# A change to a kernel

A Trainium2 kernel in raw Bass. Each change is traced through the code before it is run; then its result is given, and at the end why.

## The inputs

From the reference program:

~~~python
D_MODEL = 1024
BATCH = 1
SEQ = 512
DEPTH = 1
N_META = 16
D_MIX = D_MODEL
D_SC = D_MIX // 2
D_CF = D_MIX - D_SC
N_GROUPS_SC = 8
N_GROUPS_CF = 8
SC_WIDTH = 3
CF_WIDTH = 31
D_IN = 3 * D_SC + 2 * D_CF
PEER_HEADS = 8
PEER_N_KEYS = 128
PEER_N_EXPERTS = PEER_N_KEYS * PEER_N_KEYS
PEER_D_KEY = 256
PEER_D_HALF = PEER_D_KEY // 2
PEER_TOPK = 16
PEER_CHUNK = 256
EPS = 1e-6
FFN_HIDDEN = 2816
FFN_RESIDUAL_WEIGHT = 0.5
MLA_HEADS = 8
MLA_NOPE_DIM = 64
MLA_ROPE_DIM = 32
MLA_V_DIM = 64
Q_LORA_RANK = 192
KV_LORA_RANK = 128
ROPE_THETA = 10000.0
MAX_POS_OFFSET = 1024
FOX_HEADS = 8
FOX_HEAD_DIM = 64
FOX_WIDTH = FOX_HEADS * FOX_HEAD_DIM
FOX_BF_MIN = 1.0
FOX_BF_MAX = 6.0
MLA_WIDTH = MLA_HEADS * MLA_V_DIM
Q_BLOCK = 128
RMS_EPS = 1e-6
IN_SPLIT_SIZES = (Q_LORA_RANK, KV_LORA_RANK, MLA_ROPE_DIM,
                  FOX_WIDTH, FOX_WIDTH, FOX_WIDTH, FOX_HEADS,
                  D_MODEL, D_MODEL)
IN_WIDTH = sum(IN_SPLIT_SIZES)
_drawn_inputs = setup_inputs
def setup_inputs(seed=0):
    out = dict(first_inputs(seed))
    for name, value in second_inputs(seed + 1).items():
        if name != "x":
            out[name + "_2"] = value
    return out
def setup_inputs(seed=0):
    import zlib
    import numpy as np
    out = dict(_drawn_inputs(seed))
    spreads = {}
    factors = {'cf_ln_b': 2.936,
     'out_norm_g_sc': 3.05,
     'out_norm_g_cf': 2.974,
     'norm_ffn_g': 2.762,
     'ffn1_norm_2': 6.613,
     'mix_norm_2': 8.0,
     'mla_q_lat_norm_2': 8.0,
     'mla_kv_lat_norm_2': 8.0,
     'mla_q_nope_gain_2': 8.0,
     'mla_q_rope_gain_2': 8.0,
     'mla_k_nope_gain_2': 8.0,
     'mla_k_rope_gain_2': 8.0,
     'fox_q_gain_2': 8.0,
     'fox_k_gain_2': 8.0,
     'b_gate_2': 38.303,
     'ffn2_norm_2': 19.834}
    for name, (base, spread) in spreads.items():
        noise = np.random.default_rng([zlib.crc32(name.encode()), seed]).standard_normal(out[name].shape)
        drawn = base * np.exp(spread * noise) if base else spread * noise
        out[name] = __import__('jax').numpy.asarray(drawn.astype(out[name].dtype))
    for name, factor in factors.items():
        out[name] = (out[name] * factor).astype(out[name].dtype)
    return out
~~~

## The kernel

This version passes the check below. Parts that the changes do not touch are left out, as marked.

~~~python
from contextlib import ExitStack
import numpy as np
import concourse.bass as bass
from concourse import mybir
P = 128
F = mybir.dt.float32
U = mybir.dt.uint32
I32 = mybir.dt.int32
R = mybir.dt.float32r
BF = mybir.dt.bfloat16
ALU = mybir.AluOpType
ACT = mybir.ActivationFunctionType
# ... lines 13 to 35 left out
CHUNKS = {}
# ... lines 37 to 47 left out
TILE0_TOKENS, REST = 144, 384
FIRST_LOADS = ([(("cf", i), "pair", 3 + i) for i in range(4)] + [(("sc", i), "pair", i) for i in range(3)]
# ... lines 50 to 56 stand in the diff
def is_split(key):
    return key[0] in SPLIT_LATE and key[2] == "B"
# ... lines 59 to 85 left out
SLOTS = 16
# ... lines 87 to 92 left out
TOP_ROW = {r: row + (4 if row < 128 else 6) for r, row in ROUTE_ROW.items()}
PERM_ROW = {r: TOP_ROW[r] + 3 for r in range(1, 16)}
BACK_ROW = {r: TOP_ROW[r] + 5 for r in range(1, 16)}
# ... lines 96 to 107 stand in the diff
        self.bank, self.before, self.nth, self.after, self.when = bank, before, nth, after, when
class Plan:
    def __init__(self):
        self.fills, self.outs, self.at, self.uses, self.clock = [0] * 8, [0] * 8, 0, {}, 0.0
    def add(self, stage, banks, us=0.0, told=True):
        each = us if isinstance(us, tuple) else (us,) * len(banks)
        n = sum(1 for k in self.uses if k[0] == stage)
        for j, b in enumerate(banks):
            self.fills[b] += told
            self.outs[b] += 1
            self.clock += each[j]
            self.uses[stage, n + j] = Use(b, self.outs[b] - 1, self.fills[b], self.outs[b], self.clock)
# ... lines 120 to 127 left out
def plan_banks():
# ... lines 129 to 140 left out
    for c in range(8):
        p.add("q1", [0])
        p.add("S1", [0])
        if c == 5:
            p.add("ms", [0])
# ... lines 146 to 152 stand in the diff
    p.add("ysc", ring + [6, 7])
# ... lines 154 to 239 left out
class Paced:
    def __init__(self, steps):
        self.steps, self.due = steps, next(steps)
    def until(self, us):
        while self.due is not None and self.due <= us:
            self.due = next(self.steps, None)
def program(nc, x, meta, wts, uv, rows, cols, pos, ident, tri, mask, out):
    with ExitStack() as ctx:
        def sb(name, shape, dt=F):
            return ctx.enter_context(nc.sbuf_tensor(name, shape, dt))
        def sem(name):
            return ctx.enter_context(nc.semaphore(name))
        B = plan_banks().uses
        bank = [ctx.enter_context(nc.psum_tensor(f"bank{i}", [P, 512], F)) for i in range(8)]
        full = [sem(f"bank{i}_full") for i in range(8)]
# ... lines 255 to 259 left out
        idt = sb("idt", [P, P])
# ... lines 261 to 276 left out
        def row(name):
# ... lines 278 to 297 left out
        sq_wide, rt_wide, silu_cf = sem("wide_squared"), sem("wide_root"), sem("cf_silu")
# ... lines 299 to 305 stand in the diff
        yt_hi, mt_sum, mt_hi = sem("mixer_rounded"), sem("branches_added"), sem("branches_rounded")
        pairs_in = [sem(f"pair_landed{i}") for i in range(NPAIR)]
        dotted, diagd, v_used = sem("dotted"), sem("diag_made"), sem("v_used")
        routed, topped, expd = sem("routed"), sem("top_found"), sem("gates_exp")
        g_step = sem("gate_sum_inverted")
        gated, curved, weighed = sem("gates_ready"), sem("act_gelu"), sem("weighed")
# ... lines 312 to 329 left out
        MISC, CHAIN, PAIR = 2048, 3584, RAW - 2048 * NPAIR
# ... lines 331 to 337 left out
        YT0 = ar("yt0", CHAIN + 11264, 1024).rearrange("p (k t) -> p k t", k=8)
        tmp0 = [ar(f"factor0{i}", CHAIN + 12288 + 144 * i, 144) for i in range(2)]
        wide0 = [ar(f"wide0{i}", a, 512) for i, a in enumerate((CHAIN + 8192, CHAIN + 9472))]
# ... lines 341 to 343 left out
        XTR = ar("xt_rest", CHAIN + 5120, 8 * REST).rearrange("p (k t) -> p k t", k=8)
# ... lines 345 to 354 left out
        HN = [ar(f"hn{t}", a, 1024) for t, a in enumerate((CHAIN + 10240, CHAIN + 10240, 0, 1024))]
        HD = [[ar(f"hd{t}{j}", a + 1024 * j, 1024) for j in range(2)] for t, a in enumerate((CHAIN, S0))]
        HT = ar("ht", CHAIN + 4096, 4096).rearrange("p (t k n) -> p t k n", t=4, k=8)
# ... lines 358 to 373 left out
        gat = scratch("gat", 16 * SLOTS).rearrange("p (b n) -> p b n", b=SLOTS)
        idx = scratch("idx", 16 * SLOTS, U).rearrange("p (b n) -> p b n", b=SLOTS)
# ... lines 376 to 417 left out
        FTS = {"1": [FT2[0], ar("ft_early", LAYER + 10752, 8 * HALF, R).rearrange("p (k t) -> p k t", k=8)], "m": FT2, "2": parted("ft_late", CHAIN, CHAIN + 2048, 8)}
# ... lines 419 to 428 left out
        id2, ixf = kr_at[:, 0:64], [kr2_at[:, 16 * i:16 * i + 16] for i in range(2)]
# ... lines 430 to 437 left out
        def halves_of(s, k, kt, sl, n=2048):
# ... lines 439 to 450 left out
        def filled(e, stage, n):
            b = B[stage, n]
            e.wait_ge(full[b.bank], b.nth)
            return bank[b.bank], outs[b.bank]
        def taken(e, stage, n):
            b = B[stage, n]
            e.wait_ge(outs[b.bank], b.after)
# ... lines 458 to 475 left out
        def loads(e):
            def chunk(c):
# ... lines 478 to 487 left out
                at_ = CHUNKS[c.key[0]][0] + c.key[1]
                e.dma_start(wbufs[c.slot][:, 0:c.n], wts[at_, :, 0:c.n]).then_inc(w_in[c.slot], 16)
            def first(n):
# ... lines 491 to 530 left out
        def products(e):
            def mm(o, a, b, start, stop):
                return e.matmul(o, a, b, start=start, stop=stop)
# ... lines 534 to 537 left out
            def fresh(stage, n):
                b = B[stage, n]
                if b.before:
                    e.wait_ge(outs[b.bank], b.before)
                return bank[b.bank], full[b.bank]
# ... lines 543 to 561 left out
            def tile0_in(n):
# ... lines 563 to 566 left out
                for j in range(2):
                    for kt in range(8):
                        ins = mm(o[:, j * (b_ - a):(j + 1) * (b_ - a)], w[:, kt, j * P:(j + 1) * P], XT0[:, kt, a:b_],
                                 kt == 0, kt == 7)
                ins.then_inc(done, 1)
            def ring_weights(key, k):
# ... lines 573 to 589 stand in the diff
                    for ct in range(4):
                        ins = mm(o[:, m:m + 1], src[:, ct * P:(ct + 1) * P], onest[:, 0:1], ct == 0, ct == 3)
                ins.then_inc(done, 1)
            def colsum(stage, i, srcs, n):
                o, done = fresh(stage, i)
                for ct in range(4):
                    ins = mm(o[:, 0:n], onest[:], srcs[ct], ct == 0, ct == 3)
                ins.then_inc(done, 1)
            def y_out(stage, n, w, lhs, k0):
                o, done = fresh(stage, n)
# ... lines 600 to 639 stand in the diff
            for n in range(2):
                taken(e, "norm0", 2 + n)
            tile0_in(0)
            for n in range(1, 10):
# ... lines 644 to 695 stand in the diff
                for n in range(6):
                    yield SC_OUT[n]
# ... lines 698 to 708 stand in the diff
                yield VAR
                e.wait_ge(sq_wide, 10)
                colsum("var", 1, wide_var, REST)
                def cf_out(t):
# ... lines 713 to 717 left out
                    e.wait_ge(sq_wide, 10 + t)
# ... lines 719 to 722 left out
                turned_rows("hn", "hn", 1, HN[1])
                yield from cf_out(3)
                yield from call(0)
                yield 107
# ... lines 727 to 734 stand in the diff
                h, a, b_ = CALLS[c]
                n = (b_ - a) * P
                yield CALL_ROW[c]
# ... lines 738 to 740 left out
                w = ring_weights(("wr", h), 8)
# ... lines 742 to 751 stand in the diff
                    for t in range(b_ - a):
                        ins = mm(o[:, t * P:(t + 1) * P], QT[c % 2][:, s, t * P:(t + 1) * P], kv_[:, 2 * h + s, :], True, True)
# ... lines 754 to 765 left out
            def add_row(i):
# ... lines 767 to 769 left out
                for h in range(2):
                    if begun:
                        fresh("mix", 2 * t + h)
# ... lines 773 to 779 stand in the diff
                elif i >= HALF and ON_PE[i]:
# ... lines 781 to 788 stand in the diff
                    e.wait_ge(w_in[c.slot], c.landed)
# ... lines 790 to 799 left out
            def rows_times(stage, n0, pieces, lhs, ready=None, width=512, by_tile=0, between=()):
# ... lines 801 to 804 left out
                for m, i in order:
# ... lines 806 to 815 left out
                    if m == len(pieces) - 1:
                        ins.then_inc(full[use[i].bank], 1)
# ... lines 818 to 864 left out
            def ffn(f, p):
# ... lines 866 to 886 left out
                for h in range(2):
                    rows_times(f"down{f}{p}", 2 * h, [((f"d{f}", h * 6 + q, p), 4 if q < 5 else 2) for q in range(6)], hidden,
                               None if h else lambda i, kt: made(kt), by_tile=2 if h and p == "B" else 0,
                               between={(0, 1): lambda: first_columns("mB"), (4, 1): lambda: turned_unscaled("mB", 0, 1)}
# ... lines 891 to 897 left out
            def chain(p):
# ... lines 899 to 903 left out
                rows_times("lat" + p, 0, [(("lat", 0, p), 4), (("lat", 1, p), 4)], ft,
                           None if p == "A" else lambda i, kt: e.wait_ge(ft_lo, 6 if kt < 4 else 7 + i), 360,
                           between={(0, 0): lambda: turned_unscaled("mB", 1, 1)} if p == "B" else ())
# ... lines 907 to 943 left out
                for h in range(2):
                    rows_times("wo" + p, 2 * h, [(("wo", 2 * h, p), 4), (("wo", 2 * h + 1, p), 4)], mt,
                               None if h else lambda i, kt: e.wait_ge(m_add, 8 * nth + kt + 1),
                               by_tile=2 if h and p == "B" else 0,
                               between={(0, 0): lambda: first_columns("2B"), (0, 1): lambda: turned_unscaled("2B", 0, 1)}
# ... lines 949 to 1044 left out
        def vector(e):
# ... lines 1046 to 1048 left out
            def tt(o, a, b, op):
                return e.tensor_tensor(o, a, b, op)
# ... lines 1051 to 1097 left out
            tt(id2, idt[:, 0:64], idt[:, 64:128], ALU.add).then_inc(masks, 1)
# ... lines 1099 to 1135 left out
            e.tensor_copy(zpadr[:, :, 0:2], zpad0[:, :, 144:146]).then_inc(heads_kept, 1)
            convs = [conv(YT0[:, ct, :], zpad0, "sc", 3, ct, 16, P, 5 + ct, sc_done) for ct in range(4)]
# ... lines 1138 to 1154 stand in the diff
            def add_tile(stage, n, t, h, scale=None, after=None):
                o, out_ = filled(e, stage, n)
# ... lines 1157 to 1166 left out
            def spread(i, dst, rate_, n):
# ... lines 1168 to 1170 left out
                tt(dst, dst, rate_.unsqueeze(1).to_broadcast([P, 4, n]), ALU.mult).then_inc(nrm, 1)
            taps = [conv(YTR[:, 4 + ct, :], upadr, "cf", 31, ct, 0, REST, 9 + ct, taps_done) for ct in range(4)]
            def pump(n):
                while n and taps:
                    if next(taps[0], taps) is taps:
                        taps.pop(0)
                    else:
                        n -= 1
            def rest_u(ct):
                o, out_ = filled(e, "R", 2 * ct)
                taken(e, "R", 2 * ct + 1)
                tt(upadr[:, ct, 30:30 + REST], o[:, 0:REST], tmpr[ct % 2], ALU.mult).then_inc(out_, 1)
            def rest_z(ct):
# ... lines 1184 to 1190 stand in the diff
            e.wait_ge(y_rs, 1)
# ... lines 1192 to 1202 stand in the diff
                ga = COLS[gname][0]
# ... lines 1204 to 1219 left out
            def turned_rest(k, i, tmps, qs=(0, 1)):
                for q in qs:
                    hi, lo = (x[:, 4 * q:4 * q + 4, i * P:(i + 1) * P] for x in FTS[k[0]])
                    e.wait_ge(ft_hi, rank(k, i, q) + 1)
                    tt(lo, four(tmps[rank(k, i, q) % len(tmps)]), hi.bitcast(F), ALU.subtract).then_inc(ft_lo, 1)
# ... lines 1225 to 1230 left out
            def hidden_rest(f, c):
                e.wait_ge(h_hi, 22 * (f - 1) + c + 1)
                tt(H2[1][:, c, :], fsg[c % 4], H2[0][:, c, :].bitcast(F), ALU.subtract).then_inc(h_lo, 1)
# ... lines 1234 to 1250 left out
                add_tile(f"down{f}B", 2 * h + i, T0["B"] + i, h, hrs[:, 2 * (f - 1) + i:2 * (f - 1) + i + 1])
# ... lines 1252 to 1320 left out
            heads = [0, 0]
# ... lines 1322 to 1386 left out
            def gate_scaled(c):
                o, out_ = filled(e, "gateB", c)
                taken(e, "ratemB", 0)
                at, first = 0, 2 * c
# ... lines 1391 to 1397 left out
            def attention(p):
                t0, nth = T0[p], NTH[p]
                for n in range(38):
# ... lines 1401 to 1420 left out
                    if p == "B" and n >= 6 and (n - 6) % 8 == 7:
                        r = (n - 6) // 8
                        hi, lo = (x[:, :, r % 2 * P:(r % 2 + 1) * P] for x in (YFT2 if r < 2 else YMT2))
# ... lines 1424 to 1438 left out
            def chain(p):
# ... lines 1440 to 1519 left out
                for c in range(4):
# ... lines 1521 to 1528 left out
                    if c % 2:
# ... lines 1530 to 1537 left out
                        for n in range(4 * (c // 2), 4 * (c // 2) + 4 if p == "B" else 0):
                            e.wait_ge(mt_hi, n + 1)
                            tt(MT2[1][:, n, :], SIG[p][n], MT2[0][:, n, :].bitcast(F), ALU.subtract).then_inc(m_add, 1)
# ... lines 1541 to 1578 left out
            def row_out(t):
                e.wait_ge(n_rs, NORMS["hn"] + t + 1)
# ... lines 1581 to 1589 stand in the diff
                        if i % 16 >= 4:
                            yield i
                            pump(2)
# ... lines 1593 to 1600 left out
                row = 7
                for ct, due in enumerate((14, 19, 28, 34)):
# ... lines 1603 to 1609 left out
                    row = due + 2
                for ct, due in enumerate((40, 41, 47, 49)):
# ... lines 1612 to 1614 left out
                    row = due
# ... lines 1616 to 1670 left out
            def route(n):
# ... lines 1672 to 1682 left out
                tt(cand.rearrange("p (a b) -> p a b", a=16), vals[:, 0, :].unsqueeze(2).to_broadcast([P, 16, 16]),
                   vals[:, 1, :].unsqueeze(1).to_broadcast([P, 16, 16]), ALU.add).then_inc(v_step, vs_.up())
# ... lines 1685 to 1700 left out
                tt(oh, oh, idu.unsqueeze(2).to_broadcast([P, 2, 16, 16]), ALU.mult).then_inc(v_step, vs_.up())
# ... lines 1702 to 1704 left out
                yield
# ... lines 1706 to 1725 stand in the diff
                    for m in range(4):
                        taken(e, "hd", i // 32 + m)
                landed(e, i)
                x_ = HD[i // 128][i % 2] if i < HALF else HN[i // 128]
# ... lines 1730 to 1737 left out
            def mixed_in(t, n):
                used(n)
                for h in range(2):
                    b = B["mix", 2 * t + h]
                    r = resid[:, t, h * 512:(h + 1) * 512]
                    tt(r, bank[b.bank][:], r, ALU.add).then_inc(outs[b.bank], 1)
# ... lines 1744 to 1747 left out
            def final_row(t):
                e.wait_ge(fin_rs, t + 1)
# ... lines 1750 to 1756 stand in the diff
                    if k % 8 == ROUTE_AT[n]:
# ... lines 1758 to 1765 left out
                    for _ in range(STEPS[n]):
# ... lines 1767 to 1773 stand in the diff
                        for h in range(2):
# ... lines 1775 to 1804 left out
        def scalar(e):
            ss = Count()
            def act(o, i, f, **kw):
                return e.activation(o, i, f, **kw)
# ... lines 1809 to 1880 left out
            def gained(dst, gname, ct):
# ... lines 1882 to 1895 stand in the diff
            act(warm, warm, ACT.Silu).then_inc(s_step, ss.up())
            e.wait_ge(nrm, 1)
            for ct in range(4):
                act(YT0[:, 4 + ct, :], YT0[:, 4 + ct, :], ACT.Silu, scale=col("ln_g", ct), bias=col("ln_b", ct)).then_inc(silu_cf, 1)
            filled(e, "ms", 0)
            e.wait_ge(silu_cf, 4)
            act(wide0[1].rearrange("p (c n) -> p c n", c=4), YT0[:, 4:8, :], ACT.Square).then_inc(sq_wide, 1)
            e.wait_ge(sq_wide, 3)
            for ct in range(4):
                gained(YT0[:, 4 + ct, :], "g_cf", ct)
            def rest_gate(ct):
                o, out_ = filled(e, "R", 2 * ct + 1)
                if ct >= 2:
                    taken(e, "R", 2 * ct - 4)
                act(tmpr[ct % 2], o[:, 0:REST], ACT.Sigmoid).then_inc(out_, 1)
            def rest_tap(ct):
                taken(e, "R", 2 * ct)
                e.wait_ge(heads_kept, 1)
                tap(YTR[:, 4 + ct, :], upadr, "cf", 31, ct, col("cf_b", ct), 0, REST)
            def rest_xv(ct):
                o, out_ = filled(e, "R", 8 + 2 * ct)
                taken(e, "R", *((4 + 2 * ct,) if ct < 2 else (8 + 2 * ct - 3,)))
                act(tmpr[ct % 2], o[:, 0:REST], ACT.Copy).then_inc(out_, 1)
            def rest_sc_tap(ct):
# ... lines 1920 to 1927 stand in the diff
                for i in range(2):
# ... lines 1929 to 1942 left out
            def rates_spread(k):
                for i in range(2):
# ... lines 1945 to 1948 left out
                    act(rate_on[i], idt[:], ACT.Copy, scale=nrs[:, c:c + 1]).then_inc(rate_diag, 1)
# ... lines 1950 to 2073 left out
            def chain(p):
# ... lines 2075 to 2193 left out
            def head_q(c):
                o, out_ = filled(e, "q1", c)
                act(QS[c % 2], o[:, 0:256], ACT.Copy).then_inc(out_, 1)
            def head_S(c):
                o, out_ = filled(e, "S1", c)
                act(S[:, 0, 2 * c:2 * c + 2, :], o[:, 0:256].rearrange("p (s n) -> p s n", s=2), ACT.Copy).then_inc(out_, 1)
# ... lines 2200 to 2203 left out
            def row_turned(t):
                for q in range(2):
                    o, out_ = filled(e, "hn", 2 * t + q)
                    act(HT[:, t, 4 * q:4 * q + 4, :], o[:].rearrange("p (j n) -> p j n", j=4), ACT.Copy).then_inc(out_, 1)
            def doubled(t):
                if t:
                    e.wait_ge(routed, 8)
                for j in range(2):
                    for h in range(2):
                        o, out_ = filled(e, "hd", 4 * t + 2 * j + h)
                        act(HD[t][j][:, h * 512:(h + 1) * 512], o[:], ACT.Copy).then_inc(out_, 1)
# ... lines 2215 to 2249 stand in the diff
                for t in range(3):
                    yield 53 + t
                    act(wide_ms[t].rearrange("p (c n) -> p c n", c=4), cubed(YTR[:, 0:4, :], t), ACT.Square).then_inc(sq_wide, 1)
                e.wait_ge(sq_wide, 6)
# ... lines 2254 to 2260 stand in the diff
                for ct in range(4):
                    act(wide_var[ct], YTR[:, 4 + ct, :], ACT.Square).then_inc(sq_wide, 1)
                yield VAR + 3
                taken(e, "var", 1)
# ... lines 2265 to 2271 left out
                for t in range(3):
                    act(wide_ms[t].rearrange("p (c n) -> p c n", c=4), cubed(YTR[:, 4:8, :], t), ACT.Square).then_inc(sq_wide, 1)
                e.wait_ge(sq_wide, 13)
# ... lines 2275 to 2289 left out
                doubled(1)
                for c in range(1, len(CALLS)):
# ... lines 2292 to 2297 stand in the diff
            head_q(1)
            head_S(1)
            def gates(n):
                r = n % SLOTS
                e.wait_ge(topped, n + 1)
                act(sm[:, r, 0:1], gat[:, r, 0:1], ACT.Copy, scale=-1.0).then_inc(s_step, ss.up())
                e.wait_ge(s_step, ss.n)
                act(gat[:, r, :], gat[:, r, :], ACT.Exp, bias=sm[:, r, 0:1], accum_out=sm[:, r, 1:2]).then_inc(expd, 1)
            def final_row(t):
# ... lines 2307 to 2311 left out
                act(HN[t], resid[:, t, :], ACT.Square, accum_out=nss[:, FINAL + t:FINAL + t + 1]).then_inc(fin_sq, 1)
            def weigh(i):
# ... lines 2314 to 2317 left out
                act(c_, a, ACT.Copy, scale=C0).then_inc(curved, 1)
# ... lines 2319 to 2325 stand in the diff
                e.wait_ge(curved, 4 * i + 2)
                act(t_, s_, ACT.Tanh, scale=c_, bias=c_).then_inc(curved, 1)
# ... lines 2328 to 2336 stand in the diff
                    weigh(i)
                    if ON_PE[i]:
# ... lines 2339 to 2343 left out
                        else:
                            act((diag if i < LAST_ON_PE else late_diag)[j], idt[:], ACT.Copy, scale=wgt[:, j:j + 1]).then_inc(diagd, 1)
                    for r, row_ in TOP_ROW.items():
                        if row_ == i:
# ... lines 2348 to 2354 stand in the diff
                        rounded(EARLY)
            first.until(1e9)
# ... lines 2357 to 2364 left out
        def pool(e):
# ... lines 2366 to 2381 left out
            def chain(p):
                t0, nth = T0[p], NTH[p]
                def head_rate(j):
                    e.wait_ge(hn_ms, j + 1)
                    e.tensor_tensor(sm8[(3 * j + 2) % 12], sm8[(3 * j + 1) % 12], mh[:], ALU.pow).then_inc(hn_rs, 1)
                if p == "A":
                    yield from rates("1" + p)
                else:
                    rate("1B", 1)
                yield from rates("m" + p)
                for j, k in enumerate((t0, 4 + t0, 8 + t0)):
                    yield when("fq" + p, 0)
                    e.wait_ge(lat_ms, 3 * nth + j + 1)
                    e.tensor_tensor(qr_[:, k:k + 2], qi_[:, k:k + 2], mh[:, 0:2], ALU.pow).then_inc(lat_rs, 1)
                for j, (which, i) in enumerate((("fq", 0), ("fq", 1), ("fk", 0), ("fk", 1))):
                    yield when(which + p, i) + 3.0
                    head_rate(10 * nth + j)
                for j, n in enumerate((2, 2, 5, 13, 13, 16)):
                    yield when("look" + p, n)
                    head_rate(10 * nth + 4 + j)
                yield from rates("2" + p)
                if p == "A":
                    yield clock(505)
                    rate("1B", 0)
# ... lines 2406 to 2410 left out
            def gates(n):
# ... lines 2412 to 2415 left out
                e.tensor_scalar(gat[:, r, :], gat[:, r, :], sm[:, r, 2:3], 0.5, ALU.mult, ALU.mult).then_inc(gated, 1)
            def rest():
                yield 64
                y_rate("ms", 1, 1, 4)
                for stage, t, due in (("m", 1, 98), ("m", 2, 101), ("s", 1, 103), ("s", 2, 107), ("m", 3, 110), ("s", 3, 115)):
                    yield due
                    if stage == "m":
                        y_rate("mc", t, 4 + t, 5 + t)
                    else:
                        rate("hn", t)
            e.wait_ge(padded, 4)
            gates(0)
            first, between = Paced(chain("A")), Paced(rest())
            for i in range(PAIRS):
                n, k = divmod(i, 16)
                first.until(clock(i - 8))
                between.until(i)
                for r in range(1, SLOTS):
                    if i == TOP_ROW[r] + 5:
# ... lines 2435 to 2441 stand in the diff
                    filled(e, "ysc", i)
# ... lines 2443 to 2448 left out
                e.indirect_dma_start(pair[i % NPAIR], None, uv, bass.IndirectOffsetOnAxis(
                    ap=idx[:, n % SLOTS, k:k + 1], axis=0)).then_inc(pairs_in[i % NPAIR], 16)
# ... lines 2451 to 2479 left out
        kt = -(-block.shape[0] // P)
        dst = w[CHUNKS[name][0] + k]
# ... lines 2482 to 2565 left out
~~~

## The check

Each version is built for the chip and then run in the instruction-level simulator with its race detector on. The run must end, and the outputs must be finite and agree with the reference within bounds. A version can fail by a data race, a semaphore race, a deadlock, NaN or inf, wrong values, a read of memory that it has not written, or a refusal by the build. The simulator fills memory that was never written with NaN and refuses most reads of bytes that still belong to an earlier tile.

## Change 1, to the kernel above

~~~diff
--- before.py
+++ after.py
@@ -50,7 +50,7 @@
                + [(("sc", 3), "raw", 0), (("bg", 0), "raw", 1), (("bg", 1), "raw", 2)]
                + [(("wout", 0), "pair", 0), (("wout", 2), "pair", 1), (("wout", 1), "pair", 2), (("wout", 3), "raw", 0)])
 RAW_BEFORE = [2, 1, 1]
-ORDER = ([(k, 2048) for k in [("wq", 1), ("wq", 2), ("sc", 0), ("sc", 1), ("wq", 3), ("sc", 2), ("sc", 3), ("bg", 0), ("wq", 4),
+ORDER = ([(k, 2048) for k in [("wq", 1), ("wq", 2), ("sc", 0), ("sc", 1), ("sc", 2), ("wq", 3), ("sc", 3), ("bg", 0), ("wq", 4),
                               ("bg", 1), ("wq", 5), ("wout", 0), ("wout", 2), ("wq", 6), ("wq", 7), ("wout", 1), ("wout", 3)]]
          + [(("wr", i), 2048) for i in range(8)] + chain_order("A") + chain_order("B"))
 SPLIT_LATE = ("f1", "d1", "lat", "fqkv", "gate", "br", "wo", "f2", "d2")
@@ -96,12 +96,13 @@
 PE_USES = [i // 2 if i <= HALF else HALF // 2 + sum(ON_PE[HALF:i]) for i in range(PAIRS + 1)]
 ADDED = [max(0, i - HALF - sum(ON_PE[HALF:i])) for i in range(PAIRS + 1)]
 PIECES = [(name, c, j) for name, n in (("cf", 4), ("sc", 4), ("bg", 2)) for c in range(n) for j in range(2)]
-PIECE_ROW = [0, 0, 0, 0, 0, 1, 2, 3, 8, 11, 14, 16, 22, 25, 28, 31, 34, 37, 42, 45]
-Q_ROW = {3: 19, 4: 39, 5: 48, 6: 69, 7: 74}
+PIECE_ROWS = [(1, 1), (1, 3), (3, 3), (5, 5), (9, 9), (11, 11), (13, 15), (15, 17), (17, 19), (23, 25), (25, 27), (29, 29),
+              (31, 33), (35, 35), (39, 41), (43, 43)]
+Q_ROW = {2: 7, 3: 21, 4: 37, 5: 47, 6: 69, 7: 74}
 SC_SQUARES, SC_OUT = 56, [57, 59, 61, 63, 65, 67]
 MEAN, VAR = 80, 84
 CALLS = [(0, 1, 2), (1, 1, NT), (2, 1, NT), (0, 2, NT)] + [(h, 1, NT) for h in range(3, 8)]
-CALL_ROW = [104, 118, 124, 129, 136, 142, 150, 158, 166]
+CALL_ROW = [104, 118, 124, 129, 134, 142, 149, 157, 165]
 CALL_OF = {(h, t): c for c, (h, a, b) in enumerate(CALLS) for t in range(a, b)}
 class Use:
     def __init__(self, bank, before, nth, after, when):
@@ -146,7 +147,7 @@
     p.add("mean", [0])
     p.add("var", [0])
     p.add("mc", [0, 0, 0])
-    p.add("perm", [1] * 16)
+    p.add("perm", [1] * 32)
     p.add("mix", [4, 5], told=False)
     ring = [6, 7, 2, 3]
     p.add("R", ring * 4)
@@ -299,7 +300,6 @@
         cen, nrm, y_rs = sem("cf_centred"), sem("y_scaled"), sem("y_rate")
         y_hi = sem("y_gained")
         sc_done = sem("sc_done")
-        permuted = sem("lists_permuted")
         slots_in = [sem(f"first_landed{i}") for i in range(NPAIR)]
         masks = sem("masks_made")
         ft_hi, ft_lo, h_hi, h_lo = sem("rows_rounded"), sem("rows_split"), sem("hidden_rounded"), sem("hidden_split")
@@ -573,17 +573,20 @@
                 c = W[key]
                 e.wait_ge(w_in[c.slot], c.landed)
                 return wbufs[c.slot][:, 0:c.n].rearrange("p (k n) -> p k n", k=k)
-            def rest_in(n):
+            def rest_in(n, part):
                 name, c, j = PIECES[n]
                 if name == "cf":
                     e.wait_ge(slots_in[3 + c], 16)
                     w = pair[3 + c].rearrange("p (k n) -> p k n", k=8)
                 else:
                     w = ring_weights((name, c), 8)
-                o, done = fresh("R", n)
-                for kt in range(8):
-                    ins = mm(o[:, 0:REST], w[:, kt, j * P:(j + 1) * P], XTR[:, kt, :], kt == 0, kt == 7)
-                ins.then_inc(done, 1)
+                b = B["R", n]
+                if part == 0:
+                    fresh("R", n)
+                for kt in range(4 * part, 4 * part + 4):
+                    ins = mm(bank[b.bank][:, 0:REST], w[:, kt, j * P:(j + 1) * P], XTR[:, kt, :], kt == 0, kt == 7)
+                if part:
+                    ins.then_inc(full[b.bank], 1)
             def mean_squares(stage, n, srcs):
                 o, done = fresh(stage, n)
                 for m, src in enumerate(srcs):
@@ -600,40 +603,41 @@
                 for k in range(4):
                     ins = mm(o[:], lhs(k0 + k), w[:, k, :], k == 0, k == 3)
                 ins.then_inc(done, 1)
-            def head_q(c):
+            def head_q(c, parts=(0, 1)):
                 if c == 0:
                     e.wait_ge(wq0_in, 16)
                     w = wq0.rearrange("p (k n) -> p k n", k=8)
                 else:
                     w = ring_weights(("wq", c), 8)
-                o, done = fresh("q1", c)
-                for s in range(2):
+                b = B["q1", c]
+                for s in parts:
+                    if s == 0:
+                        fresh("q1", c)
                     for kt in range(8):
-                        ins = mm(o[:, s * P:(s + 1) * P], w[:, kt, s * P:(s + 1) * P], HT[:, 0, kt, :], kt == 0, kt == 7)
-                ins.then_inc(done, 1)
+                        ins = mm(bank[b.bank][:, s * P:(s + 1) * P], w[:, kt, s * P:(s + 1) * P], HT[:, 0, kt, :], kt == 0, kt == 7)
+                    if s:
+                        ins.then_inc(full[b.bank], 1)
             def head_S(c):
                 taken(e, "q1", c)
                 o, done = fresh("S1", c)
                 for s in range(2):
                     ins = mm(o[:, s * P:(s + 1) * P], QS[c % 2][:, s * P:(s + 1) * P], kv_[:, 2 * c + s, :], True, True)
                 ins.then_inc(done, 1)
-            def doubled(t):
+            def doubled(t, j):
                 e.wait_ge(n_row, NORMS["hn"] + t + 1)
+                for h in range(2):
+                    o, done = fresh("hd", 4 * t + 2 * j + h)
+                    for c in range(0, P, 64):
+                        ins = mm(o[c:c + 64, :], idt[:, 64 * j:64 * j + 64], HN[t][:, h * 512:(h + 1) * 512], True, True)
+                    ins.then_inc(done, 1)
+            def permute(r, m):
+                e.wait_ge(gated if m else routed, r + 1)
+                src = gat[:, r % SLOTS, :] if m else ixf[r % 2]
+                o, done = fresh("perm", 2 * r + m)
                 for j in range(2):
-                    for h in range(2):
-                        o, done = fresh("hd", 4 * t + 2 * j + h)
-                        for c in range(0, P, 64):
-                            ins = mm(o[c:c + 64, :], idt[:, 64 * j:64 * j + 64], HN[t][:, h * 512:(h + 1) * 512], True, True)
-                        ins.then_inc(done, 1)
-            def permute(r):
-                e.wait_ge(routed, r + 1)
-                e.wait_ge(gated, r + 1)
-                o, done = fresh("perm", r)
-                for m, src in enumerate((ixf[r % 2], gat[:, r % SLOTS, :])):
-                    for j in range(2):
-                        for c in range(0, P, 64):
-                            at_ = 32 * m + 16 * j
-                            ins = mm(o[c:c + 64, at_:at_ + 16], idt[:, 64 * j:64 * j + 64], src, True, True)
+                    for c in range(2):
+                        ins = mm(o[64 * c:64 * c + 64, 8 * j:8 * j + 8], idt[:, 64 * j:64 * j + 64],
+                                 src.rearrange("p (q e) -> p e q", e=2)[:, c, :], True, True)
                 ins.then_inc(done, 1)
             row_in(0)
             row_in(1)
@@ -644,52 +648,57 @@
                 tile0_in(n)
                 if n < 4:
                     row_in(n + 1)
+            for n in (8, 9):
+                taken(e, "norm0", n)
+            rest_in(0, 0)
             e.wait_ge(late_in, 96)
             e.wait_ge(keys_in, 16)
-            taken(e, "norm0", 8)
-            taken(e, "norm0", 9)
-            rest_in(0)
             e.wait_ge(taps_done, 4)
             colsum("mean", 0, [YT0[:, 4 + ct, :] for ct in range(4)], P)
+            rest_in(0, 1)
+            e.wait_ge(sq_wide, 1)
+            colsum("var", 0, [wide0[0][:, ct * P:(ct + 1) * P] for ct in range(4)], P)
             e.wait_ge(y_hi, 4)
             y_out("ysc", 0, first_weights(10).rearrange("p (k n) -> p k n", k=4), lambda k: YT0[:, k, :], 0)
             e.wait_ge(sq_wide, 2)
-            colsum("var", 0, [wide0[0][:, ct * P:(ct + 1) * P] for ct in range(4)], P)
             mean_squares("ms", 0, [wide0[1]])
             y_out("ysc", 1, first_weights(11).rearrange("p (k n) -> p k n", k=4), lambda k: YT0[:, k, :], 0)
-            rest_in(1)
+            e.wait_ge(sq_wide, 3)
+            mean_squares("mc", 0, [wide0[1]])
             e.wait_ge(y_hi, 8)
             y_out("ycf", 0, first_weights(12).rearrange("p (k n) -> p k n", k=4), lambda k: YT0[:, k, :], 4)
             y_out("ycf", 1, first_weights(13).rearrange("p (k n) -> p k n", k=4), lambda k: YT0[:, k, :], 4)
-            e.wait_ge(sq_wide, 3)
-            mean_squares("mc", 0, [wide0[1]])
-            rest_in(2)
+            rest_in(1, 0)
+            rest_in(1, 1)
             turned_rows("hn", "hn", 0, HN[0])
             for n in range(2):
                 taken(e, "hn", n)
             head_q(0)
             head_S(0)
-            doubled(0)
+            for j in range(2):
+                doubled(0, j)
             head_q(1)
             head_S(1)
-            permute(0)
-            head_q(2)
-            head_S(2)
-            rest_in(3)
+            permute(0, 0)
+            rest_in(2, 0)
+            permute(0, 1)
+            rest_in(2, 1)
+            rest_in(3, 0)
+            rest_in(3, 1)
+            def pieces():
+                for n in range(4, 20):
+                    for part in range(2):
+                        yield PIECE_ROWS[n - 4][part]
+                        rest_in(n, part)
+            def heads():
+                for c, row in Q_ROW.items():
+                    yield row
+                    head_q(c, (0,))
+                    yield row + 1
+                    head_q(c, (1,))
+                    yield row + 3
+                    head_S(c)
             def rest():
-                for n in range(4, 20):
-                    for c, row in Q_ROW.items():
-                        if c <= 5 and PIECE_ROW[n - 1] < row <= PIECE_ROW[n]:
-                            yield row
-                            head_q(c)
-                            yield row + 2
-                            head_S(c)
-                    yield PIECE_ROW[n]
-                    rest_in(n)
-                yield Q_ROW[5]
-                head_q(5)
-                yield Q_ROW[5] + 2
-                head_S(5)
                 yield SC_SQUARES
                 e.wait_ge(sq_wide, 6)
                 mean_squares("ms", 1, wide_ms)
@@ -698,11 +707,6 @@
                     e.wait_ge(y_hi, 12)
                     y_out("ysc", 2 + n, ring_weights(("wout", 2 * (n // 3)), 4),
                           lambda k: YTR[:, k, n % 3 * P:(n % 3 + 1) * P], 0)
-                for c in (6, 7):
-                    yield Q_ROW[c]
-                    head_q(c)
-                    yield Q_ROW[c] + 2
-                    head_S(c)
                 yield MEAN
                 e.wait_ge(taps_done, 8)
                 colsum("mean", 1, [YTR[:, 4 + ct, :] for ct in range(4)], REST)
@@ -727,8 +731,9 @@
                 turned_rows("hn", "hn", 2, HN[2])
                 yield 114
                 turned_rows("hn", "hn", 3, HN[3])
-                yield 115
-                doubled(1)
+                for j in range(2):
+                    yield 115 + 2 * j
+                    doubled(1, j)
                 for c in range(1, len(CALLS)):
                     yield from call(c)
             def call(c):
@@ -742,10 +747,12 @@
                 for s in range(2):
                     o, done = fresh("q3", 2 * c + s)
                     for kt in range(8):
+                        if kt % 4 == 0:
+                            yield CALL_ROW[c] + 2 * s + kt // 4
                         ins = mm(o[:, 0:n].rearrange("p (t n) -> p t n", n=P), w[:, kt, s * P:(s + 1) * P], HT[:, a:b_, kt, :],
                                  kt == 0, kt == 7)
                     ins.then_inc(done, 1)
-                yield CALL_ROW[c] + 3
+                yield CALL_ROW[c] + 5
                 for s in range(2):
                     taken(e, "q3", 2 * c + s)
                     o, done = fresh("S3", 2 * c + s)
@@ -773,7 +780,7 @@
                     b = B["mix", 2 * t + h]
                     ins = mm(bank[b.bank][:], (diag if i < LAST_ON_PE else late_diag)[i % 8], pair[i % NPAIR][:, 1024 + h * 512:1536 + h * 512], begun, done)
                 ins.then_inc(v_used, 1)
-            between = Paced(rest())
+            strands = Paced(pieces()), Paced(heads()), Paced(rest())
             for i in range(LAST_ON_PE):
                 if i < HALF and i % 2:
                     add_pair(i - 1)
@@ -781,8 +788,10 @@
                     add_row(i)
                 for r, row in PERM_ROW.items():
                     if row == i:
-                        permute(r)
-                between.until(i)
+                        for m in range(2):
+                            permute(r, m)
+                for strand in strands:
+                    strand.until(i)
             def piece(key, k):
                 c = W[key]
                 if c.s is None:
@@ -1138,17 +1147,18 @@
             for _ in range(2):
                 for g in convs:
                     next(g)
+            def centred(i, dst, n):
+                o, out_ = filled(e, "mean", i)
+                tt(dst, dst, o[:, 0:n].unsqueeze(1).to_broadcast([P, 4, n]), ALU.subtract).then_inc(out_, 1)
             def gated_y(stage, n, cols_, dst, nth, inc=True):
                 o, out_ = filled(e, stage, n)
                 e.wait_ge(sc_done, nth)
                 ins = tt(dst, dst, o[:, cols_], ALU.mult)
                 if inc:
                     ins.then_inc(out_, 1)
+            centred(0, YT0[:, 4:8, :], P)
             for ct in range(4):
                 gated_y("w0", 8 + ct // 2, slice(ct % 2 * P, ct % 2 * P + P), YT0[:, ct, :], ct + 1, ct % 2)
-            def centred(i, dst, n):
-                o, out_ = filled(e, "mean", i)
-                tt(dst, dst, o[:, 0:n].unsqueeze(1).to_broadcast([P, 4, n]), ALU.subtract).then_inc(out_, 1)
             def y_mean(stage, n, a, b_):
                 o, out_ = filled(e, stage, n)
                 ts(yms[:, a:b_], o[:, 0:b_ - a], 1.0, EPS, ALU.mult, ALU.add).then_inc(out_, 1)
@@ -1184,7 +1194,6 @@
                 o, out_ = filled(e, "R", 8 + 2 * ct + 1)
                 taken(e, "R", 8 + 2 * ct)
                 tt(zpadr[:, ct, 2:2 + REST], o[:, 0:REST], tmpr[ct % 2], ALU.mult).then_inc(out_, 1)
-            centred(0, YT0[:, 4:8, :], P)
             variance(0, rstd0, P)
             spread(0, YT0[:, 4:8, :], rstd0, P)
             y_mean("ms", 0, 0, 1)
@@ -1192,11 +1201,9 @@
             e.wait_ge(x_in[0], 16)
             for h in range(2):
                 add_tile("ysc", h, 0, h, yrs[:, 0:1])
-            rest_u(0)
             e.wait_ge(late_in, 96)
             e.tensor_copy(idb[:], idt[:]).then_inc(masks, 1)
             e.tensor_copy(maskb[:], maskf[:]).then_inc(masks, 1)
-            pump(10)
             y_mean("mc", 0, 4, 5)
             def normed_in(k, gname):
                 stage = "norm" + k if k[0] != "m" else "norm_" + k
@@ -1581,9 +1588,9 @@
                 scaled_row(NORMS["hn"] + t, t, HN[t], "g_ffn").then_inc(n_row, 1)
             y_added(0)
             mean_of("hn", 0)
-            pump(2)
             row_out(0)
-            pump(14)
+            rest_u(0)
+            pump(8)
             def rest():
                 def conv_rows(a, b_):
                     for i in range(a, b_):
@@ -1706,20 +1713,14 @@
                 mine()
                 if n < SLOTS:
                     if n >= 2:
-                        taken(e, "perm", n - 2)
+                        taken(e, "perm", 2 * n - 4)
                     stt(ixf[n % 2], ef[:, 0, :], 128.0, ef[:, 1, :], ALU.mult, ALU.add).then_inc(routed, 1)
                 else:
                     stt(idx[:, r, :], ef[:, 0, :], 128.0, ef[:, 1, :], ALU.mult, ALU.add).then_inc(routed, 1)
-            def lists_back(r):
-                o, out_ = filled(e, "perm", r)
-                for m, dst in enumerate((idx, gat)):
-                    for k in range(2):
-                        half_ = slice(64 * k, 64 * k + 64)
-                        src = o[half_, 32 * m:32 * m + 32].rearrange("p (j q e) -> p q j e", j=2, e=2)[:, :, :, k]
-                        ins = e.tensor_copy(dst[half_, r, :].rearrange("p (q j) -> p q j", j=2), src)
-                        if m + k < 2:
-                            ins.then_inc(permuted, 1)
-                ins.then_inc(out_, 1)
+            def lists_back(r, m):
+                o, out_ = filled(e, "perm", 2 * r + m)
+                e.tensor_copy((gat if m else idx)[:, r, :].rearrange("p (q j) -> p q j", j=2),
+                              o[:, 0:16].rearrange("p (j q) -> p q j", j=2)).then_inc(out_, 1)
             def dot(i):
                 b = pair[i % NPAIR]
                 if i in (0, 128):
@@ -1750,7 +1751,8 @@
                 scaled_row(FINAL + t, t, resid[:, t, :], "g_fin").then_inc(x2_done, 1)
             for _ in route(0):
                 pass
-            lists_back(0)
+            for m in range(2):
+                lists_back(0, m)
             first, steps, between = Paced(chain("A")), iter(()), Paced(rest())
             for n in range(32):
                 for k in range(16):
@@ -1767,7 +1769,8 @@
                         next(steps, None)
                     for r, row_ in BACK_ROW.items():
                         if row_ == i:
-                            lists_back(r)
+                            for m in range(2):
+                                lists_back(r, m)
                     between.until(i)
                     if i == HALF + 12:
                         mixed_in(2, i - 1)
@@ -1882,14 +1885,14 @@
                 act(dst, dst, ACT.Copy, scale=col(gname, ct)).then_inc(y_hi, 1)
             def cubed(src, t):
                 return src[:, :, t * P:(t + 1) * P]
+            taken(e, "mean", 0)
+            act(wide0[0].rearrange("p (c n) -> p c n", c=4), YT0[:, 4:8, :], ACT.Square).then_inc(sq_wide, 1)
             for n in (8, 9):
                 taken(e, "w0", n)
             act(wide0[1].rearrange("p (c n) -> p c n", c=4), YT0[:, 0:4, :], ACT.Square).then_inc(sq_wide, 1)
-            e.wait_ge(sq_wide, 1)
+            e.wait_ge(sq_wide, 2)
             for ct in range(4):
                 gained(YT0[:, ct, :], "g_sc", ct)
-            taken(e, "mean", 0)
-            act(wide0[0].rearrange("p (c n) -> p c n", c=4), YT0[:, 4:8, :], ACT.Square).then_inc(sq_wide, 1)
             taken(e, "var", 0)
             act(rstd0, rstd0, ACT.Sqrt).then_inc(rt_wide, 1)
             e.wait_ge(s_step, ss.n)
@@ -1920,8 +1923,6 @@
                 taken(e, "R", 8 + 2 * ct + 1)
                 e.wait_ge(heads_kept, 2)
                 tap(YTR[:, ct, :], zpadr, "sc", 3, ct, None, 0, REST)
-            rest_gate(0)
-            rest_tap(0)
             def normed(k, p, ready):
                 stage = "norm" + k if k[0] != "m" else "norm_" + k
                 t0 = T0[p]
@@ -2215,35 +2216,31 @@
             def call(c):
                 h, a, b_ = CALLS[c]
                 n = (b_ - a) * P
-                yield CALL_ROW[c] + 2
                 for s in range(2):
+                    yield CALL_ROW[c] + 2 + 2 * s
                     o, out_ = filled(e, "q3", 2 * c + s)
                     act(QT[c % 2][:, s, 0:n], o[:, 0:n], ACT.Copy).then_inc(out_, 1)
                 for s in range(2):
-                    yield CALL_ROW[c] + 5 + s
+                    yield CALL_ROW[c] + 6 + s
                     o, out_ = filled(e, "S3", 2 * c + s)
                     act(S[:, a:b_, 2 * h + s, :], o[:, 0:n].rearrange("p (t n) -> p t n", t=b_ - a), ACT.Copy).then_inc(out_, 1)
+            def heads():
+                for c, row in Q_ROW.items():
+                    yield row + 2
+                    head_q(c)
+                    yield row + 4
+                    head_S(c)
             def rest():
-                def singles(lo, hi):
-                    for c, row in Q_ROW.items():
-                        if lo <= row < hi:
-                            yield row + 1
-                            head_q(c)
-                            yield row + 3
-                            head_S(c)
                 for ct, due in ((1, 0), (2, 4), (3, 6)):
                     yield due
                     rest_gate(ct)
                     yield due + 1
                     rest_tap(ct)
                 for ct, due in enumerate((13, 18, 27, 33)):
-                    if ct:
-                        yield from singles((0, 13, 18, 27)[ct], due)
                     yield due
                     rest_xv(ct)
                     yield due + 2
                     rest_sc_tap(ct)
-                yield from singles(33, 52)
                 yield 53
                 for ct in range(4):
                     taken(e, "R", 16 + ct)
@@ -2254,7 +2251,6 @@
                 for ct in range(4):
                     yield 55 + ct // 2
                     gained(YTR[:, ct, :], "g_sc", ct)
-                yield from singles(52, 80)
                 yield MEAN + 3
                 taken(e, "mean", 1)
                 filled(e, "ms", 1)
@@ -2292,6 +2288,8 @@
                     yield from call(c)
             row_squared(0)
             row_turned(0)
+            rest_gate(0)
+            rest_tap(0)
             head_q(0)
             head_S(0)
             doubled(0)
@@ -2319,7 +2317,7 @@
                 act(s_, a, ACT.Square, scale=0.044715 ** 0.5).then_inc(curved, 1)
                 if k == 0:
                     if n < SLOTS:
-                        taken(e, "perm", n)
+                        taken(e, "perm", 2 * n + 1)
                     else:
                         e.wait_ge(gated, n + 1)
                 act(h_, a, ACT.Copy, scale=gat[:, n % SLOTS, k:k + 1]).then_inc(curved, 1)
@@ -2328,9 +2326,7 @@
                 e.wait_ge(curved, 4 * i + 4)
                 act(wgt[:, j:j + 1], t_, ACT.Identity, scale=h_, bias=h_).then_inc(weighed, 1)
             gates(0)
-            head_q(2)
-            head_S(2)
-            first, between = Paced(chain("A")), Paced(rest())
+            first, strands = Paced(chain("A")), (Paced(heads()), Paced(rest()))
             for n in range(32):
                 for k in range(16):
                     i, j = 16 * n + k, (16 * n + k) % 8
@@ -2348,7 +2344,8 @@
                             gates(r)
                     if k == 2 and n and n % 8 == 0:
                         final_row(n // 8 - 1)
-                    between.until(i)
+                    for strand in strands:
+                        strand.until(i)
                     first.until(clock(i))
                     if i == PAIRS - 3:
                         row_used(e, PAIRS - 5)
@@ -2435,7 +2432,7 @@
                         gates(r)
                 if k == 0:
                     if n < SLOTS:
-                        e.wait_ge(permuted, 3 * n + 2)
+                        taken(e, "perm", 2 * n)
                     else:
                         e.wait_ge(routed, n + 1)
                 if i < 2:
~~~

### Trace

1. Hunks, in order.
 - `ORDER` swaps ("sc",2) and ("wq",3).
 - `PIECE_ROWS`, `Q_ROW` and `CALL_ROW` change the issue rows.
 - The plan gives bank 1 thirty-two `perm` uses. `permuted` goes.
 - `rest_in` and `head_q` split in two parts. `doubled` is taken per `j`.
 - `permute(r, m)` writes 16 columns per list.
 - The PE prologue reorders R0 to R3, `var`, `mc` and head 2.
 - PE gets three strands. `call` yields inside its `kt` loop.
 - Vector moves `centred(0)` and `rest_u(0)` and pumps less. `lists_back` copies one list per call.
 - Scalar swaps the two wide squares, moves `rest_gate(0)` and `rest_tap(0)`, and gets a heads strand.
 - Pool waits on `perm` 2n.

2. Does the new permutation give the same list? For c=0 PE writes `o[0:64, 8*j:8*j+8]` from `src.rearrange("p (q e) -> p e q", e=2)[:, c, :]`, so row m, column 8j+q holds src[64j+m, 2q]. For c=1, row 64+m holds src[64j+m, 2q+1]. Vector writes destination column 2q+j from source column 8j+q. The old code took column 16j+2q+k for half k and put it at 2q+j. The values are identical, and all 128 rows by 16 columns read were written. The output partitions start at 0 and 64, and the strided inner step is in the free dimension, so the operands are legal. Each of the four matmuls starts and stops alone. A cleared written-bit leaves the data, as the Trainium skill's PSUM page states, so later starts in the bank destroy nothing.

3. Are the list waits renumbered correctly? Uses are 2r+m. Vector reuses `ixf[n % 2]` after `taken(e, "perm", 2 * n - 4)`, which is list 0 of route n-2. Pool reads idx after use 2n, the idx copy. Scalar reads gat after use 2n+1. At n=0 these are 0 and 1, at n=8 they are 16 and 17, at n=15 they are 30 and 31. `gat` is overwritten only after `filled` on its own permutation, which PE issued after `gated`. All closed.

4. Both lists now pass through bank 1 in turn, so PE at `PERM_ROW` (TOP+3) must wait for `lists_back(r, 0)`, which vector runs at TOP+5. Can that circle? PE waits before its strands of row P=TOP+3. Vector must finish dot P+2 and its strand through P+1. The copy stands before `between.until(i)` in row P+2. Its dots need gathers, whose pair slots were released at row P+2-NPAIR. The loads name pair 6, so NPAIR is at least 7 and that row is at most P-5, already added. Vector's printed R readers are at 14, 19, 28, 34, 40, 41, 47 and 49. Their pieces 9, 11, 13, 15, 16 to 19 finish on PE at 11, 17, 25, 29, 33, 35, 41 and 43. Every gap is at least 2, so none needs PE strand row P by vector row P+1. The dues of the y additions are left out.

5. R ring [6,7,2,3]: from piece 6 on, piece n waits for the drain of n-4. Piece 12 at row 17 needs `rest_xv(0)`, due 13. Piece 13 at 23 needs `rest_z(0)`, due 14. Piece 16 at 31 needs `rest_xv(2)`, due 27. Piece 19 at 43 needs `rest_z(3)`, due 34. Scalar gate 2 at row 4 needs piece 5, finished at PE row 3. Gate 3 at row 6 needs piece 7 at PE row 5. The `cf` weights of pieces 4 to 7 sit in pairs 5 and 6. Piece 5 finishes at PE row 3 and piece 7 at row 5, before row 5's and row 6's gathers are indispensable to PE. Does splitting a group hurt? Only banks 0, 1, 4 and 5 are used between the halves, and only part 0 starts.

6. Heads: PE runs 7, 8 and 10 for c=2. Scalar drains q at 9 and S at 11. The last, c=7, is PE 74, 75, 77 and scalar 76, 78. c=5 ends on PE at 50, before `ms` at 56, and c=7 ends before MEAN 80, so bank 0 keeps the plan's order. The two starts in a `head_q` bank cover disjoint columns, and the first group is finished. S for head 3 now arrives at scalar row 25 rather than 22. `ROUTE_ROW` is left out, so its margin cannot be formed.

7. The weight order matches use: wq2 at 7, sc0 at 9, sc1 at 13, sc2 at 17, wq3 at 21, sc3 at 25, bg0 at 31, wq4 at 37. sc2 is released at 25, where piece 13 ends just before piece 14 starts. No inversion.

8. Prologue: scalar's square of the centred half waits `taken(e, "mean", 0)` and makes `sq_wide` 1, and PE's `var` waits 1. The sc square makes 2, and `ms` waits 2. The cf square rewrites `wide0[1]` only after `filled(e, "ms", 0)` and makes 3, and `mc` waits 3. `gained` waits 2 before overwriting YT0[0:4], so the square's read is complete. The order mean, var, ms, mc is unchanged among themselves.

9. `centred(0)` now stands before the `gated_y` that drains w0 8 and 9, while PE does R0's first half before `mean`. If R0's bank carried w0 8 or 9, that would be a cycle. Those banks are in left-out plan lines, so no cycle can be shown. The same lines hold the initial y banks against `var` and `mc`.

10. `rest_gate(0)` follows `row_turned(0)`, which needs PE's turn, which needs vector's `row_out(0)`. Vector's `rest_u(0)` comes after `row_out(0)`. PE issues R0 and R1 before the turn. This order closes. Pumping drops from 26 to 8 steps before the rows. `pump` keeps the generators' order, but whether left-out lines flush them before the second mean is not visible.

11. `call(0)` on PE now ends at row 109, so `turned_rows("hn", "hn", 2, HN[2])` slips from 107 to 109. Scalar's `call(0)` ends at 111. If its turn of row 2 follows that call, it is safe. Within a call, PE finishes halves at +1 and +3 and scalar drains at +2 and +4, then PE's S at +5 and scalar's at +6 and +7. Ordered.

12. `doubled(1, 1)` moves to PE row 117, behind `add_pair(116)`, which needs scalar's weights through 117. Scalar's `doubled(1)` drains all four in one go. If its due were 116 or less, scalar would hold row 117's weight for ever. The due is in the left-out lines just above. The next printed scalar due is 120, which leaves room for 117 or more.

13. Weighing: every printed semaphore count, bank sequence and list permutation closes. The remaining hazards are cycles through unseen dues, chiefly scalar's doubling near row 116 and R0's bank in the prologue. The riskiest new access is the second list's write into bank 1, closed by `fresh` on use 2r+1 against `lists_back(r, 0)`. The forecast is a pass, with deadlock as the likeliest alternative.

Verdict before the run: it passes the check (chance of passing: 69 in 100).

### Result

The version passed the check. It also gave the right result on a Trainium2 chip.

## Why change 1 passed

A near version deadlocked:

~~~text
DeadlockException: Deadlock detected!
simulate(): machine quiescent with 47 timeline(s) still parked — deadlock:
  core 0 I-10512: parked on SemWait { wait: SyncWait { sync_type: semaphore, id: 100, ant_name: Some("bank0_full"), wait_mode: sem_ge_imm, wait_value: Some(26), wait_reg: None }, receive_overhead_ns: 7 }
  core 0 I-16295: parked on SemWait { wait: SyncWait { sync_type: semaphore, id: 173, ant_name: Some("dotted"), wait_mode: sem_ge_imm, wait_value: Some(84), wait_reg: None }, receive_overhead_ns: 8 }
[cut]
~~~

From that version to this one:

~~~diff
--- before.py
+++ after.py
@@ -99,5 +99,5 @@
 PIECE_ROWS = [(1, 1), (1, 3), (3, 3), (5, 5), (9, 9), (11, 11), (13, 15), (15, 17), (17, 19), (23, 25), (25, 27), (29, 29),
               (31, 33), (35, 35), (39, 41), (43, 43)]
-Q_ROW = {2: 7, 3: 21, 4: 37, 5: 47, 6: 69, 7: 81}
+Q_ROW = {2: 7, 3: 21, 4: 37, 5: 47, 6: 69, 7: 74}
 SC_SQUARES, SC_OUT = 56, [57, 59, 61, 63, 65, 67]
 MEAN, VAR = 80, 84
~~~

The easiest break is the order of use in bank 0. The plan fixes it: eight `q1`/`S1` pairs (with `ms` after head 5), then `p.add("mean", [0])`. PE's `fresh("mean", 1)` therefore waits until `S1` of head 7 has been drained, so PE must issue head 7 before the mean.

In the passing kernel before the change, one generator did this: heads 6 and 7 stood ahead of `yield MEAN`. Now heads and mean run in separate strands, and only row numbers order them. `Q_ROW` 7: 74 puts the halves at 74 and 75 and `S1` at 77, before `MEAN` = 80.

The near version has 7: 81. At row 80 the heads strand is not due, but the rest strand reaches `colsum("mean", 1, ...)`. That asks for a drain of fills that PE itself would issue only at rows 81 to 84. PE stops on its own queue.

The message fits. The wait on `bank0_full` at 26 is likely a reader of a fill that never comes, and the wait on `dotted` at 84 is likely an engine stalled downstream. The printed message names neither the engines nor PE's own wait. The rule comes from the code: a bank's uses must be issued on PE in the order `plan_banks` lists them.

The trace in hindsight. The forecast was right. Step 6 decided it: head 7 on PE at 74, 75 and 77, so "c=7 ends before MEAN 80, so bank 0 keeps the plan's order". That is exactly the relation the near version breaks, though step 13 ranked other places as riskier. Steps 9, 10 and 12 rested on left-out lines: the banks of w0 8 and 9, the pump flush before the second mean, and the row of scalar's `doubled(1)`. The passing run shows that none of them fails here. Step 6's margin for head 3 against the hidden `ROUTE_ROW` is settled the same way.

To carry over. When one issue sequence is split into separately paced strands that share a PSUM bank, compare the rows of every use in that bank with the planned order. A use issued ahead of an earlier one on the same queue waits for a drain that cannot come.
